# A change to a kernel

A Trainium2 kernel in raw Bass. Each change is traced through the code before it is run; then its result is given, and at the end why.

## The inputs

From the reference program:

~~~python
D_MODEL = 1024
BATCH = 1
SEQ = 1024
DEPTH = 1
DEC_BATCH = 8
DEC_SEQ = 1
PAST_LEN = 2048
PAGE_SIZE = 128
NSA_H = 8
NSA_G = 2
NSA_HPG = NSA_H // NSA_G
HD = 64
ROT_DIM = HD // 4
ROPE_THETA = 500000.0
CMP_BLOCK = 32
CMP_STRIDE = 16
CMP_HID = 128
SLC_BLOCK = 64
N_SEL = 16
SLC_QBLOCK = 64
WINDOW = 512
WIN_QBLOCK = 128
ML_H = 4
ML_D = 128
ML_W = ML_H * ML_D
CONV_W = 4
MLSTM_CHUNK = 64
MEM_T = 256
MEM_H = 4
MEM_HD = 128
MEM_W = MEM_H * MEM_HD
N_BRANCH = 3
BRANCH_W = 512
FFN_HID = -(-8 * D_MODEL // (3 * 256)) * 256
EPS = 1e-6
IN_WIDTHS = (NSA_H * HD, 3 * NSA_H, 2 * NSA_G * HD, 2 * NSA_G * HD, 2 * NSA_G * HD,
             ML_W, ML_W, ML_H, ML_H, MEM_W, N_BRANCH * D_MODEL)
IN_W = sum(IN_WIDTHS)
F32 = jnp.float32
kernel_name = 'hybrid_nsa_mlstm_memory_decoder_step'
~~~

The reference program's inputs, by name, type and shape:

~~~text
x_prompt: float32 [1, 1024, 1024]
x_sample: float32 [8, 1, 1024]
cache_kv_cmp: float32 [160, 128, 2, 2, 64]
cache_kv_slc: float32 [160, 128, 2, 2, 64]
cache_kv_win: float32 [8, 512, 2, 2, 64]
cache_kv_mem: float32 [8, 256, 4, 2, 128]
state_C: float32 [8, 4, 128, 128]
state_n: float32 [8, 4, 128]
state_m: float32 [8, 4]
state_conv: float32 [8, 3, 512]
page_table: int32 [8, 16]
mem_prompt: float32 [1, 256, 1024]
norm_mix: float32 [1024]
w_in: float32 [1024, 5920]
q_norm: float32 [64]
k_norm_cmp: float32 [64]
k_norm_slc: float32 [64]
k_norm_win: float32 [64]
cmp_pe: float32 [32, 2, 64]
cmp_w1: float32 [2, 2048, 128]
cmp_b1: float32 [2, 128]
cmp_w2: float32 [2, 128, 64]
conv_w: float32 [4, 512]
conv_b: float32 [512]
w_ml_q: float32 [4, 128, 128]
w_ml_k: float32 [4, 128, 128]
w_ml_v: float32 [4, 128, 128]
b_igate: float32 [4]
b_fgate: float32 [4]
ml_norm: float32 [4, 128]
norm_mem: float32 [1024]
w_mem_kv: float32 [1024, 1024]
mem_q_norm: float32 [128]
mem_k_norm: float32 [128]
w_branch: float32 [3, 512, 1024]
w_out: float32 [1024, 1024]
norm_ffn: float32 [1024]
w_ffn_in: float32 [1024, 5632]
w_ffn_out: float32 [2816, 1024]
~~~

## The kernel

This version passes the check below. Parts that the changes do not touch are left out, as marked.

~~~python
from contextlib import ExitStack
import numpy as np
import concourse.bass as bass
from concourse import mybir
F32 = mybir.dt.float32
FR = mybir.dt.float32r
I32 = mybir.dt.int32
ALU = mybir.AluOpType
ACT = mybir.ActivationFunctionType
AX = mybir.AxisListType
P = 128
D = 1024
KT = D // P
S = 1024
QT = S // P
B = 8
T = S + B
TT = QT + 1
NB3, BLK = 3, T // 3
PAST, PAGE = 2048, 128
NPG = PAST // PAGE
NPHYS = 160
H, G, HPG, HD = 8, 2, 4, 64
HALF = 8
NC = 63
NCS = 127
CH = 128
WIN = 512
MH, MD = 4, 128
L = 128
NCK = S // L
XT, XH, XD = 256, 4, 128
FH = 2816
FJ = FH // P
EPS = 1e-6
BIG = 1e30
C_Q, C_G, C_KVC, C_KVS, C_U, C_O, C_I, C_F, C_MQ, C_MG = (
# ... lines 38 to 43 left out
    parts, at, n = [], {}, 0
# ... lines 45 to 47 left out
        at[name] = (n, n + a.shape[1])
# ... lines 49 to 64 left out
    col = np.arange(B * H)[None, :]
# ... lines 66 to 69 left out
CONST, CAT = constant_table()
NCONST = CONST.shape[1]
class Stage:
    retired = []
    @staticmethod
    def renew(nc):
        nc.clear_and_free_semaphores(Stage.retired)
        nc.all_engine_barrier()
        Stage.retired = []
    def __init__(self, nc, name):
        self.nc, self.name, self.ctx, self.sems = nc, name, ExitStack(), []
    def __enter__(self):
        return self
    def __exit__(self, *a):
        Stage.retired += self.sems
        return self.ctx.__exit__(*a)
    def sb(self, name, shape, dt=F32):
        return self.ctx.enter_context(self.nc.sbuf_tensor(f"{self.name}_{name}", shape, dt))
    def pair(self, name, shape):
        return pair(self.nc, self.ctx, f"{self.name}_{name}", shape)
    def sem(self, name):
        s = self.nc.alloc_semaphore(f"{self.name}_{name}")
        self.sems.append(s)
        return s
    def block(self):
        return self.nc.Block()
class Chain:
    def __init__(self, sem):
        self.sem, self.n = sem, 0
# ... lines 99 to 107 left out
def pair(nc, ctx, name, shape):
    at = (nc.sbuf_base + 31) // 32 * 32
    x = ctx.enter_context(nc.sbuf_tensor(name, shape, F32))
    return x, nc.alloc_sbuf_tensor_at(name + "_r", shape, FR, offset=at)
def high(nc, hi, x):
    return nc.scalar.activation(hi, x, ACT.Copy)
def low(nc, lo, x, hi):
    return nc.vector.tensor_tensor(lo, x, hi.bitcast(F32), ALU.subtract)
def whole(nc, x, lo, hi):
    return nc.vector.tensor_tensor(x, lo.bitcast(F32), hi.bitcast(F32), ALU.add)
def products(nc, out, pairs, first=True, last=True):
    n = len(pairs)
    for k, ((wh, wl), (xh, xl)) in enumerate(pairs):
        nc.tensor.matmul(out, wh, xh, start=(first and k == 0), stop=False)
        nc.tensor.matmul(out, wh, xl, start=False, stop=False)
        ins = nc.tensor.matmul(out, wl, xh, start=False, stop=(last and k == n - 1))
    return ins
def build(nc, I, O):
    top = ExitStack()
    Stage.retired = []
    with top:
        cst = top.enter_context(nc.sbuf_tensor("cst", [P, NCONST], F32))
        x2, x2R = pair(nc, top, "x2", [P, TT, D])
        xnT, xnR = pair(nc, top, "xnT", [P, KT, T])
        brT, brR = pair(nc, top, "brT", [P, 12, T])
        ps = top.enter_context(nc.psum_tensor("ps", [P, 8, 512], F32))
        M = dict(nc=nc, I=I, O=O, cst=cst, x2=x2, xnT=xnT, brT=brT, ps=ps)
        c = lambda name: cst[:, CAT[name][0]:CAT[name][1]]
        M["c"] = c
# ... lines 137 to 199 stand in the diff
                    for kk in range(2):
# ... lines 201 to 203 left out
                        dst = (xnT[:, 4 * kk:4 * kk + 4, t * P:t * P + w] if t < TT
                               else memT[:, 4 * kk:4 * kk + 4, (t - TT) * P:(t - TT + 1) * P])
# ... lines 206 to 239 stand in the diff
    uT, sigo, cT = brT[:, 0:4, :], brT[:, 4:8, :], brT[:, 8:12, :]
    NOUT = 8 * NB3
# ... lines 242 to 248 stand in the diff
        at_high, at_low = (0, 32), (64, 96)
# ... lines 250 to 255 left out
        sem = st.sem
        in_w, in_small, projected, kept, convolved, silued, st_turned, st_kept, tl_turned, tl_kept, out = (
            sem(n) for n in ("in_w", "in_small", "projected", "kept", "convolved", "silued", "st_turned",
# ... lines 259 to 280 stand in the diff
                sp.wait_ge(out, 32)
            @block.gpsimd
            def _(pool):
                nc.gpsimd.memset(wg[:, :, :].bitcast(F32), 0.0).then_inc(g_cleared, 1)
                pool.dma_start(sc[:, :], I["state_conv"].rearrange("b w n -> (b w) n")).then_inc(in_small, 16)
                for h in range(MH):
                    pool.dma_start(cw[:, h, :], I["conv_w"][:, h * MD:(h + 1) * MD].rearrange("w p -> p w"),
                                   allow_slow_non_contiguous=True).then_inc(in_small, 16)
                pool.dma_start(cb[:, :], I["conv_b"].rearrange("(h p) -> p h", p=P),
                               allow_slow_non_contiguous=True).then_inc(in_small, 16)
# ... lines 291 to 295 left out
            def _(pe):
                n = 0
                for j in range(8):
                    for b in range(NB3):
                        if n >= 6:
# ... lines 301 to 311 stand in the diff
                        pe.wait_ge(g_low, 1)
                        for b in range(NB3):
# ... lines 314 to 320 left out
                    if j == 4:
# ... lines 322 to 327 left out
                        pe.wait_ge(kept, 4 * NB3)
                        for h in range(MH):
                            ins = nc.tensor.transpose(ps[0:11, 7, h * P:(h + 1) * P],
                                                      uT[:, h, S - 3:T], c("ident"))
                        ins.then_inc(tl_turned, 1)
            @block.scalar
            def _(act):
# ... lines 335 to 344 stand in the diff
                        split_w(j + 1)
                    for b in range(NB3):
                        if b == 1 and 3 <= j < 7:
                            split_w(j + 1)
                        if b == 1 and j == 2:
                            act.wait_ge(in_w, 16)
# ... lines 351 to 359 left out
                    if j == 3:
                        for b in range(NB3):
# ... lines 362 to 365 left out
                            ins.then_inc(g_kept, 1)
# ... lines 367 to 370 left out
            def _(dve):
# ... lines 372 to 382 stand in the diff
                for q in range(2):
                    ins = low(nc, wg[:, :, at_low[q]:at_low[q] + MH], wif[:, :, q * MH:(q + 1) * MH],
# ... lines 385 to 388 left out
                for b in range(NB3):
                    dve.wait_ge(g_kept, b + 1)
# ... lines 391 to 421 left out
def stage_mlstm(M):
    nc, I, O, brT, ps, c = (M[k] for k in ("nc", "I", "O", "brT", "ps", "c"))
    row = M["row"]
    uT, sigo, cT = brT[:, 0:4, :], brT[:, 4:8, :], brT[:, 8:12, :]
    with Stage(nc, "ml") as st:
# ... lines 427 to 433 left out
        tok = st.sb("tok", [P, NCK, 4, MH])
        m0 = st.sb("m0", [MH, B])
# ... lines 436 to 448 stand in the diff
            ones_set = sem("ones_set")
# ... lines 450 to 457 stand in the diff
                                 allow_slow_non_contiguous=True).then_inc(in_m, 16)
                    sp.wait_ge(rows_ready, 1)
                    sp.dma_start(O["m_prompt"].rearrange("o h -> h o"), row("m")[0:MH, S - 1:S]).then_inc(out, 16)
                    sp.dma_start(O["m_sample"].rearrange("b h -> h b"), mS[:, :],
                                 allow_slow_non_contiguous=True).then_inc(out, 16)
                    sp.wait_ge(out, 32)
                @block.gpsimd
                def _(pool):
                    nc.gpsimd.memset(va[:, :, :, MD:MD + 1], 1.0).then_inc(ones_set, 1)
# ... lines 467 to 473 stand in the diff
                            for b in range(NB3):
                                if n >= 6:
                                    pe.wait_ge(kept, n - 5)
# ... lines 477 to 512 left out
                        nc.tensor.transpose(ps[:, 6, 0:P], row("stack")[:, t * L:(t + 1) * L],
                                            c("ident")).then_inc(turned, 1)
# ... lines 515 to 613 left out
    nc, I, O, brT, ps, c = (M[k] for k in ("nc", "I", "O", "brT", "ps", "c"))
    row = M["row"]
# ... lines 616 to 627 left out
        mean = s2.sb("mean", [P, 2, MH])
        ss = s2.sb("ss", [P, NCK, MH])
        junk = s2.sb("junk", [P, 2, 2, MD])
        sem = s2.sem
# ... lines 632 to 695 left out
                    nc.gpsimd.tensor_tensor(m, m, c("mhalf").to_broadcast([P, MH]), ALU.pow).then_inc(rooted, 1)
# ... lines 697 to 827 left out
def mlstm_sample(M, st, qT, kT, vs, vsT, bcs, gain):
    nc, I, O, brT, ps, c = (M[k] for k in ("nc", "I", "O", "brT", "ps", "c"))
    sigo = brT[:, 4:8, S:T]
    HB = MH * B
    with Stage(nc, "mls") as s2:
# ... lines 833 to 846 left out
        sem = s2.sem
        n_in, selr, nturn, nk, prods, dots, fed, spreadv, updated, stored, sq, ssum, pooled, rooted, nn, nkept, out, oth = (
            sem(n) for n in ("n_in", "selr", "nturn", "nk", "prods", "dots", "fed", "spreadv",
                             "updated", "stored", "sq", "ssum", "pooled", "rooted", "nn", "nkept", "out", "oth"))
        chain = Chain(sem("step"))
        c_in, cout = ([sem(f"{n}{q}") for q in range(4)] for n in ("c_in", "cout"))
        qs, ks = qT[:, :, S:T], kT[:, :, S:T]
        with s2.block() as block:
# ... lines 855 to 879 left out
                nc.gpsimd.tensor_tensor(t2[:, :, :], t2[:, :, :], bc(c("mhalf").to_broadcast([P, B]), 1, MH),
                                        ALU.pow).then_inc(rooted, 1)
# ... lines 882 to 887 left out
                nc.tensor.transpose(ps[:, 0, 0:HB], n0[:, :], c("ident")[0:HB, 0:HB]).then_inc(nturn, 1)
# ... lines 889 to 909 left out
            def _(dve):
                P1 = lambda x: x.rearrange("p (h b) -> p h b", h=MH)
                chain.link(dve, nc.vector.tensor_copy(sel[:, :, :], bc(c("ident")[0:B, 0:B], 2, P)))
# ... lines 913 to 954 left out
                dve.wait_ge(rooted, 1)
                chain.link(dve, nc.vector.tensor_tensor(hT[:, :, :], hT[:, :, :], t2[:, :, :], ALU.mult))
                chain.link(dve, nc.vector.tensor_tensor(hT[:, :, :], hT[:, :, :], bc(gain[:, :], 2, B), ALU.mult))
# ... lines 958 to 963 stand in the diff
    wv = I["w_in"].rearrange("(k p) n -> p k n", p=P)
    mv = I["w_mem_kv"].rearrange("(k p) n -> p k n", p=P)
    groups = [(wv, C_MQ + o, 256, mq, o) for o in (0, 256)]
    groups += [(wv, C_Q + o, 256, q, o) for o in (0, 256)]
    groups += [(wv, C_G, 280, gk, 0)]
    groups += [(wv, C_KVS + o, 256, kvsw, o) for o in (0, 256)]
    NX = len(groups)
# ... lines 971 to 983 stand in the diff
    kv5 = kvsw[:, :, :].rearrange("p t (r c d) -> p t r c d", c=2, d=HD)
# ... lines 985 to 987 left out
    with Stage(nc, "tok") as st:
        memh = st.sb("memh", [P, KT, XT], FR)
        junk = st.sb("junk", [P, 2, P])
# ... lines 991 to 1005 left out
        xh = lambda k: brR[:, k, :] if k < 4 else brR[:, 4 + k, :]
        sem = st.sem
        in_w = [sem(f"in_w{q}") for q in range(2)]
        projected, kept, cleared, x_high, x_low, m_high, m_low, w_high, w_low, restored, moved, squared = (
            sem(n) for n in ("projected", "kept", "cleared", "x_high", "x_low", "m_high", "m_low", "w_high",
                             "w_low", "restored", "moved", "squared"))
        in_g, meaned, sqrted, rooted, kready, mready, gated = (
            sem(n) for n in ("in_g", "meaned", "sqrted", "rooted", "kready", "mready", "gated"))
# ... lines 1014 to 1019 stand in the diff
        with st.block() as block:
            @block.sync
            def _(sp):
# ... lines 1023 to 1029 stand in the diff
                            sp.dma_start(dst, I[n].partition_broadcast(P)).then_inc(in_g, 16)
                    if g == 2:
# ... lines 1032 to 1034 left out
                    if g == 7:
                        sp.wait_ge(kept, last[4] + 1)
                        raw = gk[:, :, 24:280]
# ... lines 1038 to 1052 left out
            def _(pool):
# ... lines 1054 to 1057 left out
                pool.wait_ge(kept, last[1] + 1)
                pool.wait_ge(rooted, 1)
# ... lines 1060 to 1063 left out
            @block.tensor
            def _(pe):
# ... lines 1066 to 1075 stand in the diff
                    w = groups[g][2]
                    rows = slice(t * P, t * P + m)
                    x = (lambda k: (xh(k)[:, rows], xnR[:, k, rows])) if g < NX else (
                        lambda k: (memh[:, k, rows], memR[:, k, rows]))
                    products(nc, ps[0:m, n % 6, 0:w],
# ... lines 1081 to 1098 stand in the diff
                sq = done = 0
                for n, (g, t) in enumerate(steps):
                    act.wait_ge(projected, n + 1)
                    m = B if t == QT else P
                    for col, width, i in normed_heads(g, t):
                        if sq >= 2:
                            act.wait_ge(squared, sq - 1)
# ... lines 1106 to 1114 left out
                    if n in roots:
                        part = roots[n]
                        done += 1
                        act.wait_ge(meaned, done)
                        nc.scalar.activation(r0[:, 0:part.stop - part.start], ss[:, part], ACT.Sqrt).then_inc(sqrted, 1)
                    if n == first[NX] + 1:
                        act.wait_ge(kept, last[4] + 1)
                        nc.scalar.activation(gk[:, :, 0:24], gk[:, :, 0:24], ACT.Sigmoid).then_inc(gated, 1)
# ... lines 1123 to 1129 stand in the diff
                    nc.vector.tensor_scalar(ss[:, part], ss[:, part], 1.0 / width, EPS, ALU.mult,
                                            ALU.add).then_inc(meaned, 1)
                def root(part, n):
# ... lines 1133 to 1138 left out
                    nc.vector.tensor_tensor(ss[:, part], r, t, ALU.mult).then_inc(rooted, 1)
                    dve.wait_ge(rooted, n)
                by_head = lambda part, h: ss[:, part].rearrange("p (t h) -> p t h", h=h)
                gb = lambda g, n: bc(bc(g, 1, n), 1, TT)
                cos = c("cos").rearrange("p (t d) -> p t d", d=HALF)
                sin = c("sin").rearrange("p (t d) -> p t d", d=HALF)
# ... lines 1145 to 1152 stand in the diff
                    split_w(g)
                    if g == 3:
                        mean(at_mq, XD, 1)
                        root(at_mq, 1)
                    if g == 5:
                        mean(at_q, HD, 3)
                        root(at_q, 2)
                        dve.wait_ge(in_g, 80)
# ... lines 1161 to 1189 left out
    nc, I, O, ps, c = (M[k] for k in ("nc", "I", "O", "ps", "c"))
# ... lines 1191 to 1200 left out
        sem = st.sem
        in_w, turned, kept, hid, hready, activated, outp, kmean, kroot, knorm, kturn, kdone = (
            sem(n) for n in ("in_w", "turned", "kept", "hid", "hready", "activated", "outp",
                             "kmean", "kroot", "knorm", "kturn", "kdone"))
# ... lines 1205 to 1231 left out
                        ins = nc.tensor.transpose(ps[0:m, n % 4, a * P:(a + 1) * P], src, c("ident"))
# ... lines 1233 to 1277 left out
                nc.gpsimd.tensor_tensor(kss[:, :], kss[:, :], c("mhalf")[0:NC, :].to_broadcast([NC, G]),
                                        ALU.pow).then_inc(kroot, 1)
# ... lines 1280 to 1304 left out
    nc, ps, c = (M[k] for k in ("nc", "ps", "c"))
# ... lines 1306 to 1313 left out
        sem = st.sem
        turned, qkept, scored, shifted, exped, masked, pturned, pkept, attended, used = (
            sem(n) for n in ("turned", "qkept", "scored", "shifted", "exped", "masked", "pturned", "pkept",
                             "attended", "used"))
# ... lines 1318 to 1455 left out
    nc, ps, c, brT = (M[k] for k in ("nc", "ps", "c", "brT"))
# ... lines 1457 to 1464 left out
        lo, hi = keys(u)
# ... lines 1466 to 1476 left out
        sem = st.sem
        zeroed, turned, qkept, scored, maxed, exped, pturned, pkept_a, pkept_v, attended, used, oturned, okept = (
            sem(n) for n in ("zeroed", "turned", "qkept", "scored", "maxed", "exped", "pturned", "pkept_a", "pkept_v",
                             "attended", "used", "oturned", "okept"))
# ... lines 1481 to 1522 left out
                def products(u):
                    i, h, br = units[u]
                    g = h // HPG
                    pe.wait_ge(exped, u + 1)
                    for m in range(first_item[u], first_item[u + 1]):
                        if m >= 2:
                            wait_kept(pe, m - 1)
                        _, a, n = items[m]
                        for b in range(n):
                            ins = nc.tensor.transpose(ps[:, 4 + m % 2, b * P:(b + 1) * P],
                                                      p_[:, u % 2, (a + b) * P:(a + b + 1) * P], c("ident"))
                        ins.then_inc(pturned, 1)
# ... lines 1535 to 1645 left out
    nc, O, ps, c, brT = (M[k] for k in ("nc", "O", "ps", "c", "brT"))
# ... lines 1647 to 1658 left out
        sem = st.sem
        turned, qkept, scored, maxed, exped, normed, pturned, pkept_a, pkept_v, attended, okept = (
            sem(n) for n in ("turned", "qkept", "scored", "maxed", "exped", "normed", "pturned", "pkept_a",
                             "pkept_v", "attended", "okept"))
# ... lines 1663 to 1826 left out
    nc, x2, brT, memT = (M[k] for k in ("nc", "x2", "brT", "memT"))
    flat = x2[:, :, :].rearrange("p t d -> p (t d)")
    mflat = memT[:, :, :].rearrange("p k t -> p (k t)")
    for n, name in enumerate(("qS", "qrS", "kvS", "mqS")):
        M[name] = mflat[0:B, n * 512:(n + 1) * 512]
# ... lines 1832 to 1856 left out
    nc, I, ps, c = (M[k] for k in ("nc", "I", "ps", "c"))
    with Stage(nc, "sp") as st:
        sem = st.sem
        turned, kept, loaded = (sem(n) for n in ("turned", "kept", "loaded"))
# ... lines 1861 to 1904 left out
def load_kinds(eng, cache, pages, pt, b, half, in_k, in_v, keys_free=None, values_free=None):
# ... lines 1906 to 1921 left out
def stage_s_compress(M):
    nc, I, ps, c = (M[k] for k in ("nc", "I", "ps", "c"))
    flat = M["x2"][:, :, :].rearrange("p t d -> p (t d)")
# ... lines 1925 to 1928 left out
    NF, NN = NPG // 4, 128
    XW = 2 * 8 * G * NN + 8
    EARLY = 12
    with Stage(nc, "sc") as st:
        X_ = st.sb("X", [P, 2, NPG * 256])
        X = lambda b: X_[:, (b - 1) % 2, :] if b else brT[:, 8 * T:8 * T + NPG * 256]
        xh = [brR[:, at:at + XW] for at in (0, 8 * T)]
# ... lines 1936 to 1940 left out
        kcT = brT[0:HD, 0:B * G * NCS].rearrange("p (n q) -> p n q", q=NCS)
        sq = brT[:, 2048:2048 + B * G * HD].rearrange("p (n d) -> p n d", d=HD)
        vc = st.sb("vc", [P, B, G, HD])
# ... lines 1944 to 1948 left out
        pe_ = flat[:, LATE:LATE + 32].rearrange("p (c r) -> p c r", c=2)
        b1 = flat[:, LATE + 32:LATE + 34]
        sem = st.sem
# ... lines 1952 to 1962 stand in the diff
                for par in range(2):
                    src = ps[cc * HD:(cc + 1) * HD, 2 * (f % 2):2 * (f % 2) + 2, :].rearrange(
                        "p g (n s e) -> p s g n e", s=8, e=2)[:, :, :, :, par]
                    part = lambda x: x[b % 2][par * HD:(par + 1) * HD, 0:2 * 8 * G * NN].rearrange(
                        "p (c s g n) -> p c s g n", c=2, s=8, g=G)[:, cc, :, :, k * 32:(k + 1) * 32]
                    yield src, part(xh), part(xl)
        with st.block() as block:
            @block.sync
            def _(sp):
                sp.dma_start(pt[:, :], I["page_table"].rearrange("b n -> (b n)").unsqueeze(0)).then_inc(loaded, 16)
                sp.wait_ge(loaded, 16)
                for b in range(1, B):
                    if b >= 3:
                        sp.wait_ge(turned, NF * (b - 1))
                    load_pages(sp, I["cache_kv_cmp"], X(b), pt, b, 0, in_x[(b - 1) % 2])
# ... lines 1978 to 1989 stand in the diff
                    b, k = f // NF, f % NF
                    if k == 0 and b >= 1:
                        pe.wait_ge(in_x[(b - 1) % 2], 8 * NPG * ((b - 1) // 2 + 1))
                        pe.wait_ge(in_xp[(b - 1) % 2], 8 * NPG * ((b - 1) // 2 + 1))
                    if f >= 2:
                        pe.wait_ge(x_low, f - 1)
                    for g in range(G):
                        for j in range(4):
                            at = (4 * k + j) * 256 + g * 128
# ... lines 1999 to 2055 left out
            def _(act):
# ... lines 2057 to 2078 left out
                for b in range(B):
                    for k in range(4):
                        if b + 1 < B:
                            split_x((b + 1) * NF + k)
                        if k == 0 and b >= 1:
                            gelu(b - 1, 1)
# ... lines 2085 to 2090 stand in the diff
                for b in range(1, B):
# ... lines 2092 to 2094 left out
                for n, (lo, hi) in enumerate(((0, EARLY), (EARLY, B * G))):
                    pool.wait_ge(kmean, n + 1)
                    nc.gpsimd.tensor_tensor(kss[:, lo:hi], kss[:, lo:hi], c("mhalf").to_broadcast([P, hi - lo]),
                                            ALU.pow).then_inc(kroot, 1)
            @block.vector
            def _(dve):
# ... lines 2101 to 2144 left out
                dve.wait_ge(in_w, 32)
                dve.wait_ge(hid, 2 * (B - 1))
                norm(0, 0, EARLY)
                out(B - 2)
                for f in range(EARLY // 4):
                    keep_k(f)
# ... lines 2151 to 2156 stand in the diff
    NB, R = PAST // 64 + 1, B * H
    with Stage(nc, "ss") as st:
# ... lines 2159 to 2169 left out
        sem = st.sem
        scored, skept, sturned, maxed, exped, normed, pturned, pkept, attended, summed, ranked, spread, tri_ok = (
# ... lines 2172 to 2202 left out
                nc.tensor.transpose(ps[0:R, 1, 0:NCS], sT[:, :], c("ident")[0:NCS, 0:NCS]).then_inc(sturned, 1)
                pe.wait_ge(normed, 1)
                nc.tensor.transpose(ps[0:NCS, 2, 0:R], p_[:, :], c("ident")[0:R, 0:R]).then_inc(pturned, 1)
# ... lines 2206 to 2257 left out
    nc, I, ps, c, brT = (M[k] for k in ("nc", "I", "ps", "c", "brT"))
    flat = M["x2"][:, :, :].rearrange("p t d -> p (t d)")
# ... lines 2260 to 2281 left out
        sem = st.sem
# ... lines 2283 to 2286 left out
            sem(n) for n in ("turned", "kept_a", "kept_v", "scored", "skept", "maxed", "exped", "pturned", "pkept",
                             "attended", "used", "first", "newk", "oturned"))
# ... lines 2289 to 2348 left out
                            ins = nc.tensor.transpose(bank(f)[:, a * P:(a + 1) * P], src, c("ident"))
# ... lines 2350 to 2426 left out
                    nc.tensor.transpose(ps[:, 0, b * H:(b + 1) * H], oacc[:, b, :], c("ident")[0:H, 0:H])
                    ins = nc.tensor.transpose(ps[:, 1, b * XH:(b + 1) * XH], om[:, b, :], c("ident")[0:XH, 0:XH])
# ... lines 2429 to 2622 left out
                def split_w(l):
                    act.wait_ge(in_w[l % 2], 32 * (l // 2 + 1))
                    high(nc, wh[:, l % 2, :, :], w[:, l % 2, :, :]).then_inc(w_high, 1)
# ... lines 2626 to 2646 left out
                def split_w(l):
                    dve.wait_ge(w_high, l + 1)
                    low(nc, wl[:, l % 2, :, :], w[:, l % 2, :, :], wh[:, l % 2, :, :]).then_inc(w_low, 1)
# ... lines 2650 to 2766 left out
                def split_w(i):
                    act.wait_ge(in_w[i], 16)
                    q, ks = i // 2, slice(i % 2 * 4, i % 2 * 4 + 4)
                    high(nc, wh[:, q, ks, :], w[:, q, ks, :]).then_inc(w_high, 1)
# ... lines 2771 to 2796 left out
                def split_w(i):
                    dve.wait_ge(w_high, i + 1)
                    q, ks = i // 2, slice(i % 2 * 4, i % 2 * 4 + 4)
                    low(nc, wl[:, q, ks, :], w[:, q, ks, :], wh[:, q, ks, :]).then_inc(w_low, 1)
# ... lines 2801 to 2819 left out
                def mean(t):
                    m = B if t == QT else P
                    dve.wait_ge(squared, t + 1)
                    nc.vector.tensor_scalar(ss[0:m, t:t + 1], ss[0:m, t:t + 1], 1.0 / D, EPS, ALU.mult,
                                            ALU.add).then_inc(meaned, 1)
                def scale(t):
                    m = B if t == QT else P
                    dve.wait_ge(rooted, t + 1)
                    if t >= 2:
                        dve.wait_ge(turned, 2 * (t - 1))
                    nc.vector.tensor_scalar(xs[0:m, t % 2, :], x2[0:m, t, :], ss[0:m, t:t + 1],
                                            None, ALU.mult).then_inc(scaled, 1)
# ... lines 2832 to 2851 left out
def stage_ffn(M):
# ... lines 2853 to 2855 left out
    NG, NT = FJ // 2, 2 * TT
# ... lines 2857 to 3033 left out
def stage_tail(M):
    nc = M["nc"]
    with Stage(nc, "t1") as st:
        M["mixT"], M["mixR"] = st.pair("mixT", [P, KT, T])
# ... lines 3038 to 3044 stand in the diff
    ("y_prompt", (1, S, D)), ("y_sample", (B, 1, D)),
# ... lines 3046 to 3054 left out
def kernel(**inputs):
# ... lines 3056 to 3065 left out
    for name, shape in OUT_SHAPES:
        O[name] = nc.dram_tensor(f"out_{name}", shape, F32, kind="ExternalOutput").ap()
# ... lines 3068 to 3070 left out
~~~

## The check

Each version is built for the chip and then run in the instruction-level simulator with its race detector on. The run must end, and the outputs must be finite and agree with the reference within bounds. A version can fail by a data race, a semaphore race, a deadlock, NaN or inf, wrong values, a read of memory that it has not written, or a refusal by the build. The simulator fills memory that was never written with NaN and refuses most reads of bytes that still belong to an earlier tile.

## Change 1, to the kernel above

~~~diff
--- before.py
+++ after.py
@@ -137,63 +137,88 @@
         M["memT"], M["memR"] = pair(nc, top, "memT", [P, KT, XT])
         M.update(x2R=x2R, xnR=xnR, brR=brR)
         flat = x2[:, :, :].rearrange("p t d -> p (t d)")
-        names = ["ig", "lf", "b", "m", "M", "reset", "stack", "tmp"]
+        names = ["ig", "lf", "b", "m", "M", "reset", "stack"]
+        M["w3"] = flat[:, 7 * 1040:7 * 1040 + 3 * MH * MD].rearrange("p (i h e) -> p i h e", i=3, h=MH)
+        M["in_w3"] = nc.alloc_semaphore("in_w3")
+        M["in_t"] = [nc.alloc_semaphore(f"in_t{q}") for q in range(4)]
         M["row"] = lambda n: flat[:, names.index(n) * 1040:names.index(n) * 1040 + T]
         M["bias"] = top.enter_context(nc.sbuf_tensor("bias", [P, 2], F32))
+        M["spilled"], M["tok_in"], M["tok_high"] = (nc.alloc_semaphore(n) for n in ("spilled", "tok_in", "tok_high"))
         M["kc_kept"] = nc.dram_tensor("kc_kept", (HD, B * G * NCS), F32, kind="Internal").ap()
         M["vc_kept"] = nc.dram_tensor("vc_kept", (P, B * G * HD), F32, kind="Internal").ap()
         M["gS"] = top.enter_context(nc.sbuf_tensor("gS", [B, 280], F32))[:, :]
-        stage_norm(M)
+        with Stage(nc, "rp") as st:
+            M["ml_w"], M["ml_wl"] = st.pair("w", [P, 4, KT, P])
+            stage_norm(M)
+            stage_ml_proj(M)
         for s in STAGES:
             if s in RENEW_BEFORE:
                 Stage.renew(nc)
             s(M)
 def stage_norm(M):
-    nc, I, cst, xnT, ps, c = (M[k] for k in ("nc", "I", "cst", "xnT", "ps", "c"))
+    nc, I, cst, x2, xnT, ps, c = (M[k] for k in ("nc", "I", "cst", "x2", "xnT", "ps", "c"))
     NT = TT + 2
-    groups = [(t, t + 2) for t in range(0, QT, 2)] + [(QT, NT)]
+    groups = [(0, 1), (1, 2), (2, 4), (4, 6), (6, 8), (8, NT)]
+    EARLY = CAT["mhalf"][1]
     with Stage(nc, "norm") as st:
-        X = st.sb("X", [P, NT, D])
+        Xm = st.sb("X", [P, 2, D])
+        X = lambda t: x2[:, t, :] if t < TT else Xm[:, t - TT, :]
+        gr = st.sb("gain_rows", [2 * KT, P])
         gm = st.sb("gain", [P, 2, KT])
         ss = st.sb("ss", [P, NT])
         rs = st.sb("rs", [P, NT])
         junk = st.sb("junk", [P, D])
         memT = M["memT"]
-        in_c, cleared, squared, meaned, rooted, scaled, turned, stored = (
-            st.sem(n) for n in ("in_c", "cleared", "squared", "meaned", "rooted", "scaled", "turned", "stored"))
+        in_c, in_g, g_turned, g_kept, cleared, squared, meaned, rooted, scaled_a, scaled_v, turned, stored = (
+            st.sem(n) for n in ("in_c", "in_g", "g_turned", "g_kept", "cleared", "squared", "meaned", "rooted",
+                                "scaled_a", "scaled_v", "turned", "stored"))
         in_x = [st.sem(f"in_x{g}") for g in range(len(groups))]
+        in_rest = st.sem("in_rest")
         with st.block() as block:
             @block.sync
             def _(sp):
                 xp = I["x_prompt"].rearrange("o (t p) d -> p (o t) d", p=P)
-                for g, (lo, hi) in enumerate(groups[:-1]):
-                    sp.dma_start(X[:, lo:hi, :], xp[:, lo:hi, :]).then_inc(in_x[g], 16)
-                    if g == 0:
-                        sp.dma_start(cst[:, :], I["const"]).then_inc(in_c, 16)
+                sp.dma_start(X(0), xp[:, 0, :]).then_inc(in_x[0], 16)
+                sp.dma_start(cst[:, 0:EARLY], I["const"][:, 0:EARLY]).then_inc(in_c, 16)
+                for g, (lo, hi) in enumerate(groups[1:-1]):
+                    sp.dma_start(x2[:, lo:hi, :], xp[:, lo:hi, :]).then_inc(in_x[g + 1], 16)
                 sp.wait_ge(cleared, 1)
-                sp.dma_start(X[0:B, QT, :], I["x_sample"].rearrange("b o d -> (b o) d")).then_inc(in_x[-1], 16)
-                sp.dma_start(X[:, TT:NT, :], I["mem_prompt"].rearrange("o (t p) d -> p (o t) d", p=P)
+                sp.dma_start(x2[0:B, QT, :], I["x_sample"].rearrange("b o d -> (b o) d")).then_inc(in_x[-1], 16)
+                sp.dma_start(Xm[:, :, :], I["mem_prompt"].rearrange("o (t p) d -> p (o t) d", p=P)
                              ).then_inc(in_x[-1], 16)
+                load_ml_w(sp, I, M["ml_w"], 0, M["in_t"])
+                sp.dma_start(cst[:, EARLY:], I["const"][:, EARLY:]).then_inc(in_rest, 16)
+                for j in range(1, 4):
+                    load_ml_w(sp, I, M["ml_w"], j, M["in_t"])
+                sp.wait_ge(in_rest, 16)
             @block.gpsimd
             def _(pool):
-                nc.gpsimd.memset(X[:, QT, :], 0.0).then_inc(cleared, 1)
-                pool.wait_ge(in_c, 48)
+                nc.gpsimd.memset(x2[:, QT, :], 0.0).then_inc(cleared, 1)
+                pool.wait_ge(in_c, 16)
                 for g, (lo, hi) in enumerate(groups):
                     pool.wait_ge(meaned, g + 1)
                     nc.gpsimd.tensor_tensor(rs[:, lo:hi], rs[:, lo:hi], c("mhalf").to_broadcast([P, hi - lo]),
                                             ALU.pow).then_inc(rooted, 1)
             @block.scalar
             def _(act):
+                def scale(g):
+                    lo, hi = groups[g]
+                    act.wait_ge(rooted, g + 1)
+                    for t in range(lo, hi):
+                        if t % 2:
+                            nc.scalar.activation(X(t), X(t), ACT.Copy, scale=rs[:, t:t + 1]).then_inc(scaled_a, 1)
                 for n, name in enumerate(("norm_mix", "norm_mem")):
-                    act.dma_start(gm[:, n, :], I[name].rearrange("(k p) -> p k", p=P),
-                                  allow_slow_non_contiguous=True).then_inc(in_c, 16)
+                    act.dma_start(gr[n * KT:(n + 1) * KT, :], I[name].rearrange("(k p) -> k p", p=P)).then_inc(in_g, 16)
                 for g, (lo, hi) in enumerate(groups):
                     act.wait_ge(in_x[g], 32 if hi == NT else 16)
                     for t in range(lo, hi):
                         if t:
                             act.wait_ge(squared, t)
-                        nc.scalar.activation(junk[:, :], X[:, t, :], ACT.Square,
+                        nc.scalar.activation(junk[:, :], X(t), ACT.Square,
                                              accum_out=ss[:, t:t + 1]).then_inc(squared, 1)
+                    if g >= 1:
+                        scale(g - 1)
+                scale(len(groups) - 1)
             @block.vector
             def _(dve):
                 def store(t):
@@ -206,34 +231,50 @@
                         src = ps[:, n % 4, :].rearrange("p (a q) -> p a q", a=4)[:, :, 0:w]
                         gain = gm[:, 0 if t < TT else 1, 4 * kk:4 * kk + 4]
                         nc.vector.tensor_tensor(dst, src, bc(gain, 2, w), ALU.mult).then_inc(stored, 1)
-                dve.wait_ge(in_c, 48)
-                for g, (lo, hi) in enumerate(groups):
+                def mean(g):
+                    lo, hi = groups[g]
                     dve.wait_ge(squared, hi)
                     nc.vector.tensor_scalar(rs[:, lo:hi], ss[:, lo:hi], 1.0 / D, EPS, ALU.mult,
                                             ALU.add).then_inc(meaned, 1)
+                mean(0)
+                dve.wait_ge(g_turned, 1)
+                nc.vector.tensor_copy(gm[:, :, :].rearrange("p n k -> p (n k)"), ps[:, 4, 0:2 * KT]).then_inc(g_kept, 1)
+                dve.wait_ge(g_kept, 1)
+                for g, (lo, hi) in enumerate(groups):
                     dve.wait_ge(rooted, g + 1)
                     for t in range(lo, hi):
-                        nc.vector.tensor_scalar(X[:, t, :], X[:, t, :], rs[:, t:t + 1], None,
-                                                ALU.mult).then_inc(scaled, 1)
+                        if t % 2 == 0:
+                            nc.vector.tensor_scalar(X(t), X(t), rs[:, t:t + 1], None, ALU.mult).then_inc(scaled_v, 1)
+                        if t == lo and g + 1 < len(groups):
+                            mean(g + 1)
                         if t >= 2:
                             store(t - 2)
                 store(NT - 2)
                 store(NT - 1)
             @block.tensor
             def _(pe):
-                pe.wait_ge(in_c, 48)
+                pe.wait_ge(in_c, 16)
+                pe.wait_ge(in_g, 32)
+                nc.tensor.transpose(ps[:, 4, 0:2 * KT], gr[:, :], c("ident")[0:2 * KT, 0:2 * KT]).then_inc(g_turned, 1)
                 n = 0
                 for t in range(NT):
-                    pe.wait_ge(scaled, t + 1)
+                    if t % 2:
+                        pe.wait_ge(scaled_a, t // 2 + 1)
+                    else:
+                        pe.wait_ge(scaled_v, t // 2 + 1)
                     for kk in range(2):
                         if n >= 4:
                             pe.wait_ge(stored, n - 3)
                         for a in range(4):
                             k = 4 * kk + a
                             ins = nc.tensor.transpose(ps[:, n % 4, a * P:(a + 1) * P],
-                                                      X[:, t, k * P:(k + 1) * P], c("ident"))
+                                                      X(t)[:, k * P:(k + 1) * P], c("ident"))
                         ins.then_inc(turned, 1)
                         n += 1
+def load_ml_w(eng, I, w, j, in_t):
+    col = (C_U, C_O)[j // 4] + j % 4 * P
+    eng.dma_start(w[:, j % 4, :, :], I["w_in"].rearrange("(k p) n -> p k n", p=P)[:, :, col:col + P]
+                  ).then_inc(in_t[j % 4], 16)
 def stage_ml_proj(M):
     nc, I, O, xnT, brT, ps, c = (M[k] for k in ("nc", "I", "O", "xnT", "brT", "ps", "c"))
     row = M["row"]
@@ -242,7 +283,7 @@
     with Stage(nc, "mlp") as st:
         xnR = M["xnR"]
         xh = st.sb("xh", [P, KT, T], FR)
-        w, wl = st.pair("w", [P, 4, KT, P])
+        w, wl = M["ml_w"], M["ml_wl"]
         wh = st.sb("wh", [P, 4, KT, P], FR)
         wif = st.sb("wif", [P, KT, 8])
         wg = st.sb("wg", [P, KT, P], FR)
@@ -259,22 +300,22 @@
                              "st_kept", "tl_turned", "tl_kept", "out"))
         chain = Chain(sem("conv_step"))
         out_pool = sem("out_pool")
-        in_t = [sem(f"in_t{q}") for q in range(4)]
+        in_t = M["in_t"]
         x_high, x_low, w_high, w_low, restored = (sem(n) for n in ("x_high", "x_low", "w_high", "w_low", "restored"))
         g_cleared, g_high, g_low, gated, g_kept, g_added = (
             sem(n) for n in ("g_cleared", "g_high", "g_low", "gated", "g_kept", "g_added"))
         tok = lambda b: slice(b * BLK, (b + 1) * BLK)
+        halves = (slice(0, 4), slice(4, 8))
         wv = I["w_in"].rearrange("(k p) n -> p k n", p=P)
         with st.block() as block:
             @block.sync
             def _(sp):
-                for j in range(8):
-                    col = (C_U, C_O)[j // 4] + j % 4 * P
-                    if j >= 4:
-                        sp.wait_ge(projected, NB3 * (j - 3))
-                    sp.dma_start(w[:, j % 4, :, :], wv[:, :, col:col + P]).then_inc(in_t[j % 4], 16)
-                    if j == 3:
-                        sp.dma_start(wif[:, :, :], wv[:, :, C_I:C_I + 8]).then_inc(in_w, 16)
+                sp.dma_start(wif[:, :, :], wv[:, :, C_I:C_I + 8]).then_inc(in_w, 16)
+                for i, n in enumerate(("w_ml_q", "w_ml_k", "w_ml_v")):
+                    sp.dma_start(M["w3"][:, i, :, :], I[n].rearrange("h d e -> d h e")).then_inc(M["in_w3"], 16)
+                for j in range(4, 8):
+                    sp.wait_ge(projected, NB3 * (j - 3))
+                    load_ml_w(sp, I, w, j, in_t)
                 sp.wait_ge(tl_kept, 1)
                 sp.dma_start(O["conv_prompt"].rearrange("o w n -> (o w) n"), tail[0:3, :]).then_inc(out, 16)
                 sp.dma_start(O["conv_sample"][:, 2, :], tail[3:11, :]).then_inc(out, 16)
@@ -301,11 +342,14 @@
                             pe.wait_ge(kept, n - 5)
                         if b == 0:
                             pe.wait_ge(w_low, j + 1)
+                        terms = [((wh[:, j % 4, k, :], wl[:, j % 4, k, :]), (xh[:, k, tok(b)], xnR[:, k, tok(b)]))
+                                 for k in range(KT)]
                         if j == 0:
-                            pe.wait_ge(x_low, b + 1)
-                        products(nc, ps[:, n % 6, 0:BLK],
-                                 [((wh[:, j % 4, k, :], wl[:, j % 4, k, :]), (xh[:, k, tok(b)], xnR[:, k, tok(b)]))
-                                  for k in range(KT)]).then_inc(projected, 1)
+                            pe.wait_ge(x_low, 2 * b + 1)
+                        products(nc, ps[:, n % 6, 0:BLK], terms[:4], last=False)
+                        if j == 0:
+                            pe.wait_ge(x_low, 2 * b + 2)
+                        products(nc, ps[:, n % 6, 0:BLK], terms[4:], first=False).then_inc(projected, 1)
                         n += 1
                     if j == 3:
                         pe.wait_ge(g_high, 1)
@@ -335,10 +379,10 @@
                 def split_w(j):
                     act.wait_ge(in_t[j % 4], 16 * (j // 4 + 1))
                     high(nc, wh[:, j % 4, :, :], w[:, j % 4, :, :]).then_inc(w_high, 1)
+                split_w(0)
                 for b in range(NB3):
-                    high(nc, xh[:, :, tok(b)], xnT[:, :, tok(b)]).then_inc(x_high, 1)
-                    if b == 0:
-                        split_w(0)
+                    for ks in halves:
+                        high(nc, xh[:, ks, tok(b)], xnT[:, ks, tok(b)]).then_inc(x_high, 1)
                 n = 0
                 for j in range(8):
                     if j < 3:
@@ -372,11 +416,11 @@
                 def split_w(j):
                     dve.wait_ge(w_high, j + 1)
                     low(nc, wl[:, j % 4, :, :], w[:, j % 4, :, :], wh[:, j % 4, :, :]).then_inc(w_low, 1)
+                split_w(0)
                 for b in range(NB3):
-                    dve.wait_ge(x_high, b + 1)
-                    low(nc, xnR[:, :, tok(b)], xnT[:, :, tok(b)], xh[:, :, tok(b)]).then_inc(x_low, 1)
-                    if b == 0:
-                        split_w(0)
+                    for i, ks in enumerate(halves):
+                        dve.wait_ge(x_high, 2 * b + i + 1)
+                        low(nc, xnR[:, ks, tok(b)], xnT[:, ks, tok(b)], xh[:, ks, tok(b)]).then_inc(x_low, 1)
                 for j in range(1, 4):
                     split_w(j)
                 dve.wait_ge(g_high, 1)
@@ -436,13 +480,13 @@
         gain = st.sb("gain", [P, MH])
         mS = st.sb("mS", [MH, B])
         with Stage(nc, "mlq") as s2:
-            w3 = s2.sb("w3", [P, 3, MH, MD])
-            tmp = row("tmp")[0:MH, :]
+            w3 = M["w3"]
+            tmp = row("reset")[32:32 + MH, :]
             dg = s2.sb("dg", [MH, 4, MH, B])
             sm = s2.sb("sm", [MH, 4, B])
             sem = s2.sem
-            in_w, projected, kept, stepA, softened, rows_ready, exped, turned, tkept, diag, spread, in_m = (
-                sem(n) for n in ("in_w", "projected", "kept", "stepA", "softened", "rows_ready", "exped",
+            projected, kept, stepA, softened, rows_ready, exped, turned, tkept, diag, spread, in_m = (
+                sem(n) for n in ("projected", "kept", "stepA", "softened", "rows_ready", "exped",
                                  "turned", "tkept", "diag", "spread", "in_m"))
             chain = Chain(sem("gate_step"))
             out = sem("out")
@@ -450,8 +494,6 @@
             with s2.block() as block:
                 @block.sync
                 def _(sp):
-                    for i, n in enumerate(("w_ml_q", "w_ml_k", "w_ml_v")):
-                        sp.dma_start(w3[:, i, :, :], I[n].rearrange("h d e -> d h e")).then_inc(in_w, 16)
                     sp.dma_start(m0[:, :], I["state_m"].rearrange("b h -> h b"),
                                  allow_slow_non_contiguous=True).then_inc(in_m, 16)
                     sp.dma_start(gain[:, :], I["ml_norm"].rearrange("h e -> e h"),
@@ -467,7 +509,7 @@
                     pool.wait_ge(ones_set, 1)
                 @block.tensor
                 def _(pe):
-                    pe.wait_ge(in_w, 48)
+                    pe.wait_ge(M["in_w3"], 48)
                     n = 0
                     for h in range(MH):
                         for i in range(2):
@@ -958,6 +1000,13 @@
                 chain.link(dve, nc.vector.tensor_tensor(sigo, sigo, hT[:, :, :], ALU.mult))
                 dve.wait_ge(oth, 1)
                 nc.vector.tensor_copy(nout[:, :], ps[0:HB, 6, 0:P]).then_inc(nkept, 1)
+def tok_group(M, g):
+    return M["I"]["w_in"].rearrange("(k p) n -> p k n", p=P)[:, :, C_MQ + g * 256:C_MQ + (g + 1) * 256]
+def tok_weights(M, g, part, n=256):
+    half = TT * D // 4
+    at = (2 * (g % 2) + (part == "hi")) * half
+    return M["x2" if part == "raw" else "x2R"][:, :, :].rearrange("p t d -> p (t d)")[:, at:at + KT * n].rearrange(
+        "p (k n) -> p k n", k=KT)
 def stage_tok_proj(M, A):
     nc, I, O, xnT, brT, x2, ps, memT, c = (M[k] for k in ("nc", "I", "O", "xnT", "brT", "x2", "ps", "memT", "c"))
     q, gk, kvsw, mq, kvm = (A[k] for k in ("q", "gk", "kvsw", "mq", "kvm"))
@@ -971,13 +1020,9 @@
     groups += [(mv, o, 256, kvm, o) for o in (0, 256, 512, 768)]
     NGR = len(groups)
     xnR, brR, memR = M["xnR"], M["brR"], M["memR"]
-    flats = [x[:, :, :].rearrange("p t d -> p (t d)") for x in (x2, M["x2R"])]
     half = TT * D // 4
-    def weights(g, part):
-        n = groups[g][2]
-        at = (2 * (g % 2) + (part == "hi")) * half
-        return flats[part != "raw"][:, at:at + KT * n].rearrange("p (k n) -> p k n", k=KT)
-    room = [flats[0][:, (n + 1) * half - 256:(n + 1) * half] for n in (2, 3)]
+    weights = lambda g, part: tok_weights(M, g, part, groups[g][2])
+    room = [x2[:, :, :].rearrange("p t d -> p (t d)")[:, (n + 1) * half - 256:(n + 1) * half] for n in (2, 3)]
     gq, gs, gw = (room[0][:, n * HD:(n + 1) * HD] for n in range(3))
     gmq, gmk = (room[1][:, n * XD:(n + 1) * XD] for n in range(2))
     q4 = q[:, :, :].rearrange("p t (h d) -> p t h d", d=HD)
@@ -1014,6 +1059,7 @@
         chain, mchain = Chain(sem("step")), Chain(sem("mem_step"))
         out = A["prep_out"]
         steps = [(g, t) for g in range(NGR) for t in (range(TT) if g < NX else range(2))]
+        starts = (0, 1, 4, 8)
         first = {g: min(n for n, s in enumerate(steps) if s[0] == g) for g in range(NGR)}
         last = {g: max(n for n, s in enumerate(steps) if s[0] == g) for g in range(NGR)}
         roots = {last[1] + 3: at_mq, last[3] + 3: at_q, last[6] + 5: at_k, last[NGR - 1]: at_mk}
@@ -1023,7 +1069,7 @@
                 for g, (w, col, n, _, _) in enumerate(groups):
                     if g >= 2:
                         sp.wait_ge(projected, last[g - 2] + 1)
-                    sp.dma_start(weights(g, "raw"), w[:, :, col:col + n]).then_inc(in_w[g % 2], 16)
+                        sp.dma_start(weights(g, "raw"), w[:, :, col:col + n]).then_inc(in_w[g % 2], 16)
                     if g == 1:
                         for dst, n in ((gq, "q_norm"), (gs, "k_norm_slc"), (gw, "k_norm_win"), (gmq, "mem_q_norm"),
                                        (gmk, "mem_k_norm")):
@@ -1066,10 +1112,10 @@
                 for n, (g, t) in enumerate(steps):
                     if n >= 6:
                         pe.wait_ge(kept, n - 5)
-                    if t == 0:
-                        pe.wait_ge(w_low, g + 1)
-                    if g == 0 and t % 4 == 0:
-                        pe.wait_ge(x_low, 2 * min(t // 4 + 1, 2) if t < QT else 6)
+                    if t == 0 and g >= 1:
+                        pe.wait_ge(w_low, g)
+                    if g == 0 and t in starts:
+                        pe.wait_ge(x_low, 2 * starts.index(t) + 2)
                     if g == NX and t == 0:
                         pe.wait_ge(m_low, 1)
                     m = B if t == QT else P
@@ -1081,18 +1127,19 @@
                              [(x(k), (weights(g, "hi")[:, k, :], weights(g, "lo")[:, k, :])) for k in range(KT)]
                              ).then_inc(projected, 1)
             def spans():
-                for lo, hi in ((0, 512), (512, 1024), (1024, T)):
-                    for k in (0, 4):
+                for lo, hi in zip((P * t for t in starts), [P * t for t in starts[1:]] + [T]):
+                    for k in (4, 0):
                         yield slice(lo, hi), slice(k, k + 4), slice(k if k == 0 else 8, (k if k == 0 else 8) + 4)
             @block.scalar
             def _(act):
                 def split_w(g):
-                    act.wait_ge(in_w[g % 2], 16 * (g // 2 + 1))
+                    if g >= 2:
+                        act.wait_ge(in_w[g % 2], 16 * (g // 2))
                     high(nc, weights(g, "hi"), weights(g, "raw")).then_inc(w_high, 1)
                 for i, (tok, ks, kb) in enumerate(spans()):
+                    if i == 1:
+                        act.wait_ge(M["spilled"], 48)
                     high(nc, brR[:, kb, tok], xnT[:, ks, tok]).then_inc(x_high, 1)
-                    if i == 1:
-                        split_w(0)
                 high(nc, memh[:, :, :], memT[:, :, :]).then_inc(m_high, 1)
                 split_w(1)
                 act.wait_ge(cleared, 5)
@@ -1123,7 +1170,7 @@
             @block.vector
             def _(dve):
                 def split_w(g):
-                    dve.wait_ge(w_high, g + 1)
+                    dve.wait_ge(w_high, g)
                     low(nc, weights(g, "lo"), weights(g, "raw"), weights(g, "hi")).then_inc(w_low, 1)
                 def mean(part, width, g):
                     dve.wait_ge(kept, last[g] + 1)
@@ -1145,8 +1192,6 @@
                 for i, (tok, ks, kb) in enumerate(spans()):
                     dve.wait_ge(x_high, i + 1)
                     low(nc, xnR[:, ks, tok], xnT[:, ks, tok], brR[:, kb, tok]).then_inc(x_low, 1)
-                    if i == 1:
-                        split_w(0)
                 dve.wait_ge(m_high, 1)
                 low(nc, memR[:, :, :], memT[:, :, :], memh[:, :, :]).then_inc(m_low, 1)
                 for g in range(1, NX + 1):
@@ -1952,11 +1997,13 @@
         in_x = [sem(f"in_x{q}") for q in range(2)]
         in_xp = [sem(f"in_xp{q}") for q in range(2)]
         (loaded, padded, in_w, biased, w_high, w_low, turned, x_high, x_low, hid, activated, outp, okept,
-         kmean, kroot, knorm, kturn, kdone, out_v, spilled) = (
+         kmean, kroot, knorm, kturn, kdone, out_v) = (
             sem(n) for n in ("loaded", "padded", "in_w", "biased", "w_high", "w_low", "turned", "x_high",
                              "x_low", "hid", "activated", "outp", "okept", "kmean", "kroot", "knorm", "kturn",
-                             "kdone", "out_v", "spilled"))
+                             "kdone", "out_v"))
+        spilled = M["spilled"]
         chain = Chain(sem("step"))
+        tok_low = sem("tok_low")
         def spread(f):
             b, k = f // NF, f % NF
             for cc in range(2):
@@ -1978,12 +2025,15 @@
                 sp.wait_ge(kdone, EARLY // 4)
                 sp.dma_start(M["kc_kept"][:, 0:EARLY * NCS],
                              kcT[:, 0:EARLY, :].rearrange("p n q -> p (n q)")).then_inc(spilled, 16)
+                sp.wait_ge(hid, 2 * B)
+                for g in range(2):
+                    sp.dma_start(tok_weights(M, g, "raw"), tok_group(M, g)).then_inc(M["tok_in"], 16)
                 sp.wait_ge(okept, B)
                 sp.dma_start(M["vc_kept"], vc[:, :, :, :].rearrange("p b g d -> p (b g d)")).then_inc(spilled, 16)
                 sp.wait_ge(kdone, 4)
                 sp.dma_start(M["kc_kept"][:, EARLY * NCS:],
                              kcT[:, EARLY:, :].rearrange("p n q -> p (n q)")).then_inc(spilled, 16)
-                sp.wait_ge(spilled, 48)
+                sp.wait_ge(spilled, 32)
             @block.tensor
             def _(pe):
                 def fill(f):
@@ -2085,6 +2135,8 @@
                         if k == 2:
                             gelu(b, 0)
                 gelu(B - 1, 1)
+                act.wait_ge(M["tok_in"], 16 * 2)
+                high(nc, tok_weights(M, 0, "hi"), tok_weights(M, 0, "raw")).then_inc(M["tok_high"], 1)
             @block.gpsimd
             def _(pool):
                 pool.wait_ge(loaded, 16)
@@ -2151,6 +2203,9 @@
                 out(B - 1)
                 norm(1, EARLY, B * G)
                 keep_k(EARLY // 4)
+                dve.wait_ge(M["tok_high"], 1)
+                low(nc, tok_weights(M, 0, "lo"), tok_weights(M, 0, "raw"), tok_weights(M, 0, "hi")).then_inc(tok_low, 1)
+                dve.wait_ge(tok_low, 1)
 def stage_s_select(M, A):
     nc, ps, c = (M[k] for k in ("nc", "ps", "c"))
     kcT, vc, qcS, gT, oacc, selneg = (A[k] for k in ("kcT", "vc", "qcS", "gT", "oacc", "selneg"))
@@ -3038,7 +3093,7 @@
         stage_merge(M)
         stage_out(M)
     stage_ffn(M)
-STAGES = [stage_ml_proj, stage_mlstm, stage_s_compress, stage_attention, stage_samples, stage_tail]
+STAGES = [stage_mlstm, stage_s_compress, stage_attention, stage_samples, stage_tail]
 RENEW_BEFORE = [stage_s_compress, stage_attention, stage_samples, stage_tail]
 IN_SHAPES = None
 OUT_SHAPES = [
~~~

### Trace

1. The hunks, in order.
   - build: "tmp" leaves `names`. `w3` becomes x2 columns 7280..8816. `in_w3`, `in_t`, `spilled`, `tok_in` and `tok_high` become kernel-wide semaphores. `ml_w` lives in stage "rp", around norm and ml_proj.
   - stage_norm: x tiles go into x2 and memory tiles into `Xm`. There are six groups, scaling is split between ACT (odd t) and DVE (even t), the gain is turned through PSUM bank 4, and the constants load in two parts.
   - stage_ml_proj: x is split by halves, w loads are shared, and w3 is prefetched.
   - stage_mlstm: tmp moves to `row("reset")[32:36]`, and PE waits on `M["in_w3"]`.
   - stage_tok_proj: groups 0 and 1 are preloaded, and group 0 is pre-split. There are eight spans in k order (4, 0), and a wait `spilled` 48.
   - stage_s_compress: sp loads the tok weights, ACT and DVE split group 0, and the final wait drops from 48 to 32.
   - STAGES: ml_proj is removed from the list.

2. Norm loads. Groups are (0,1),(1,2),(2,4),(4,6),(6,8),(8,11). `in_x[0]` gets 16, the loop over `groups[1:-1]` gives `in_x[1..4]` 16 each, and `in_x[-1]` gets 32 from the sample rows and `Xm`. ACT waits 32 only where `hi == NT`. Tile 8 is memset by Pool, and the sample DMA follows `sp.wait_ge(cleared, 1)`. ACT therefore sees the memset through `in_x[-1]`.

3. Norm scaling: can the two scalers and `store` wait in a ring?
   - g=0: `mean(0)` needs squared 1, and DVE scales t=0. Then `mean(1)` needs squared 2, which ACT gives before `scale(0)`.
   - g=2: DVE waits rooted 3, scales t=2, and `mean(3)` needs squared 6. ACT reaches that after `scale(1)`, which needs only rooted 2. `store(1)` needs scaled_a 1, already issued.
   - g=5: t=8 gives scaled_v 5, and PE at t=8 asks 8//2+1 = 5. At t=9 it asks scaled_a 5 (tiles 1,3,5,7,9), and at t=10 scaled_v 6.
   - `scale(5)` needs rooted 6, from `mean(5)` at g=4. There is no ring.

4. Norm operands. `gr` is [16,128] and two DMAs give `in_g` 32, which PE awaits. The turn goes to bank 4, while x uses `n % 4`. DVE waits g_turned, copies, and waits g_kept before any `store`. ACT's scale operand `rs[:, t:t+1]` follows rooted. Whether "ident" lies before the end of "mhalf" is decided by constant-table lines left out.

5. ml_w across the stages. Loads 0..3 leave in norm with no wait at the block end. In mlp, ACT waits `16 * (j // 4 + 1)` per slot: 16 for j=0..3. Loads 4..7 wait projected 3, 6, 9, 12 first, then ACT asks 32. Each slot has only one load in flight.

6. Halves. ACT issues split_w(0), then six x_high. DVE waits w_high 1, then x_high 1..6. PE at b=0 asks x_low 1 and 2, at b=1 3 and 4, at b=2 5 and 6. The first `products` has start on k=0 and no stop; the second has `first=False`, so it accumulates in the same bank. The sum is complete.

7. w3. The last row, "stack", ends at 6*1040+1032 = 7272, and w3 spans 7280..8816 of 9216. PE waits 48 = three loads. tmp now starts at partition 32. A two-input Vector operation mixing it with a row at partition 0 would be a concern, but the lines using tmp are left out. Nothing printed decides that.

8. Tok weights in x2. half = 2304: raw 0 is 0..2048, hi 0 is 2304..4352, raw 1 is 4608..6656, hi 1 is 6912..8960. Rooms are 6656..6912 and 8960..9216, so they are disjoint. The loads follow `hid` 2*B. The offset LATE of `pe_` and `b1` is left out. `tok_in` has two loads, and ACT waits for the full 32. DVE waits `tok_high`, then its own `tok_low`, so group 0's split is finished in the stage.

9. Tok counts. For g=1 ACT has no in_w wait, and tok_in 32 covers it. DVE asks w_high 1 and PE w_low 1. For g=2, in_w[0] has its first 16, as `16 * (g // 2)` asks. Starts 0, 1, 4, 8 give x_low 2, 4, 6, 8, and eight spans are made. Each index agrees.

10. The spill. Three DMAs add 16 to one semaphore: early kc, then `vc` after okept, then late kc after kdone 4. Then `sp.wait_ge(spilled, 32)`. Does 32 mean early kc and vc? No wait on `spilled` stands between them, so all three can be in flight at the wait. The Trainium skill's DMA page says that completion is not FIFO per issuing engine, and that two in-flight DMAs sharing a semaphore can satisfy an intermediate count with early increments from the later one. So 32 may come from early kc plus late kc, or from early kc plus parts of vc and late kc. The old 48 was the total and could not be met otherwise.

11. What rests on that wait. `vc = st.sb("vc", ...)` belongs to stage "sc", so its bytes are released at exit, while `kcT` in brT is guarded later by ACT's `spilled` 48 before the span that writes brR 0:4. Span 0 writes only rows 8:12, beyond kcT's columns 0..2032. Thus kcT is safe, but vc's transfer may still be reading when later tiles take its place. The kernel elsewhere gives each slot its own semaphore (`in_t`, `in_x`, `in_w[g % 2]`), in keeping with unordered completion.

12. Weighing. Steps 2 to 6 and 9 close. Ident's place, tmp's partner operands and LATE stay unseen. The printed fault is the partial count of 32 among 48 unordered increments: different sets of increments can meet one wait, and this is met at the wait itself, on every schedule that has all three issued. The possible overwrite of `vc` comes later and depends on timing and allocation. The forecast is a semaphore race at `sp.wait_ge(spilled, 32)`.

Verdict before the run: it fails with a semaphore race (chance of passing: 29 in 100).

### Result

The version failed with a semaphore race.

~~~text
SemaphoreRace: SP (I-5066) waits for semaphore $105 spilled >= 32, which can be met by SP (I-3144) (incremented it to 16), SP (I-3149) (incremented it to 32) and also by SP (I-3149) (incremented it to 32), SP (I-3151) (incremented it to 48): on hardware the wait may pass after either.
~~~

## Trying a fix

Step 10 found this fault. In the message, I-3144, I-3149 and I-3151 are the early `kc_kept`, `vc_kept` and late `kc_kept` stores in order, and I-5066 is the wait for 32 on `spilled` ($105). The third increment has to be ordered after that wait.

~~~diff
--- before.py
+++ after.py
@@ -2032,7 +2032,7 @@
                 sp.dma_start(M["vc_kept"], vc[:, :, :, :].rearrange("p b g d -> p (b g d)")).then_inc(spilled, 16)
                 sp.wait_ge(kdone, 4)
+                sp.wait_ge(spilled, 32)
                 sp.dma_start(M["kc_kept"][:, EARLY * NCS:],
                              kcT[:, EARLY:, :].rearrange("p n q -> p (n q)")).then_inc(spilled, 16)
-                sp.wait_ge(spilled, 32)
             @block.tensor
             def _(pe):
~~~

Only the early `kc_kept` and `vc_kept` stores can now supply 32, because SP issues the late store after the wait. `vc` is therefore read out before its stage ends, and the late store still runs on until ACT's wait for 48. No ring arises, since neither counted store depends on the late one. The remaining risk is a hidden fault: likely candidates are `LATE` against the token weights, or a write to `brT` before that wait in lines left out. Chance of passing: 82 in 100.

The patched version passed the check.

The run confirms the patch, which cures the fault: the late store now comes after the wait, so it cannot supply the count. It gives up the overlap of that store with the two counted ones, but keeps its run past the stage end. A separate semaphore for the two counted stores would avoid that cost, provided that ACT's wait for 48 on `spilled` is changed to match. The sentence before the patch that the third increment has to be ordered after the wait is too strict: an order after the two counted increments would also be safe. The doubts about `LATE` and `brT` were not tested alone, and the patched version was not run on a chip.

## Why change 1 failed

An increment that a `wait_ge` does not count is safe if ordered after the wait or after the counted increments; here the late store's is ordered after neither. The message rests on this; the Trainium skill's DMA page agrees that completion is not FIFO. Before the change the wait took the full sum.

On a chip the stage could end while `vc`, a stage buffer, is still being read. Damage is possible if later tiles reuse those bytes soon, which left-out lines decide (not run).

The trace in hindsight. The forecast was right, and by the real cause, found in step 10. The recounts of spans (8), `half` (2304), w3 (7280..8816) and the norm semaphores hold. The ident, tmp and LATE doubts of steps 4, 7 and 8 rest on left-out lines; the patched version keeps those lines as they were and passes. Step 11's early release of `vc` is a consequence of the same wait; the patched version closes it by holding the late store back until after `sp.wait_ge(spilled, 32)`.

To carry over. When a wait on a semaphore shared by several DMAs asks for less than their total, check whether every set of increments that can reach the new value is the intended one; if not, order the uncounted transfer after the wait or after the increments that the wait counts, or give the transfers waited for a count of their own.
